# A change to a kernel

A Trainium2 kernel in raw Bass. Each change is traced through the code before it is run; then its result is given, and at the end why.

## The inputs

From the reference program:

~~~python
D_MODEL = 2048
BATCH = 1
SEQ = 256
DEPTH = 1
Q_BLOCK = 128
HEAD_WIDTH = 128
MLA_HEADS = (D_MODEL // 2) // HEAD_WIDTH
MLA_NOPE_DIM = 128
MLA_ROPE_DIM = 64
MLA_V_DIM = 128
MLA_QK_DIM = MLA_NOPE_DIM + MLA_ROPE_DIM
MLA_Q_RANK = 768
MLA_KV_RANK = 512
MLA_WIDTH = MLA_HEADS * MLA_V_DIM
FOX_HEADS = (D_MODEL // 2) // HEAD_WIDTH
FOX_HEAD_DIM = HEAD_WIDTH
FOX_WIDTH = FOX_HEADS * FOX_HEAD_DIM
D_MIX = MLA_WIDTH + FOX_WIDTH
ROPE_THETA = 10000.0
NORM_EPS = 1e-6
IN_SPLITS = (MLA_Q_RANK, MLA_KV_RANK, MLA_ROPE_DIM, MLA_WIDTH,
             FOX_WIDTH, FOX_WIDTH, FOX_WIDTH, FOX_HEADS, FOX_WIDTH)
D_IN = (MLA_Q_RANK + MLA_KV_RANK + MLA_ROPE_DIM + MLA_WIDTH
        + 4 * FOX_WIDTH + FOX_HEADS)
HEAD_DIM = 128
HEADS_PER_GROUP = 4
DILATED_GROUPS = ((128, 1), (512, 4), (2048, 16))
N_ATT_GROUPS = 3
N_ATT_HEADS = N_ATT_GROUPS * HEADS_PER_GROUP
ATT_WIDTH = N_ATT_HEADS * HEAD_DIM
ATT_OUT_WIDTH = HEADS_PER_GROUP * HEAD_DIM
ROPE_DIM = HEAD_DIM // 4
def setup_inputs(seed=0):
    out = dict(first_inputs(seed))
    for name, value in second_inputs(seed + 1).items():
        if name != "x":
            out[name + "_2"] = value
    return out
def setup_inputs(seed=0):
    import zlib
    import numpy as np
    out = dict(_drawn_inputs(seed))
    spreads = {}
    factors = {'g_q_latent': 8.0,
     'g_kv_latent': 5.775,
     'g_post': 3.767,
     'ffn1_norm_2': 3.575,
     'mix_norm_2': 2.919,
     'sg_ln_g_2': 6.772,
     'sg_ln_b_2': 30.933,
     'sg_b_2': 4.781,
     'ffn2_norm_2': 4.054,
     'b_forget': 57.032}
    for name, (base, spread) in spreads.items():
        noise = np.random.default_rng([zlib.crc32(name.encode()), seed]).standard_normal(out[name].shape)
        drawn = base * np.exp(spread * noise) if base else spread * noise
        out[name] = __import__('jax').numpy.asarray(drawn.astype(out[name].dtype))
    for name, factor in factors.items():
        out[name] = (out[name] * factor).astype(out[name].dtype)
    return out
~~~

## The kernel

This version passes the check below. Parts that the changes do not touch are left out, as marked.

~~~python
import math
from contextlib import ExitStack
import concourse.bass as bass
from concourse import mybir
F32 = mybir.dt.float32
F32R = mybir.dt.float32r
I32 = mybir.dt.int32
ACT = mybir.ActivationFunctionType
ALU = mybir.AluOpType
AX = mybir.AxisListType
P = 128
D = 2048
SEQ = 256
HALVES = SEQ // P
W = 512
KD = D // P
CHUNKS = D // W
# ... lines 18 to 23 stand in the diff
HEADS = 8
QK = NOPE + ROPE
FOX = HEADS * P
C_LAT, C_GM = 0, QR + KVR + ROPE
# ... lines 28 to 44 left out
TILES = 2
RING = 4
AHEAD = 3
G_D = KD // TILES
# ... lines 49 to 51 left out
FIRST_UNITS = ([("lat", G_D, W), ("lat", G_D, W), ("lat", G_D, LAT2)]
               + [("uq", QR // P // TILES, W)] * 3 + [("ukv", KVR // P // TILES, W)] * 4
               + [("fox", G_D, W)] * 6 + [("gate", G_D, W)] * 4)
FIRST_GROUPS = sum(g for _, g, _ in FIRST_UNITS)
LAT2_FIRST, LAT2_END = 2 * G_D, 3 * G_D
ALL_GROUPS = (FIRST_GROUPS + CHUNKS * G_D + 2 * (FF_CHUNKS * 2 * G_D + CHUNKS * KF // TILES)
              + 15 * G_D + CHUNKS * (2 * G_D + 2 + 6) + CHUNKS * G_D)
FFN1_READY = 3 + 2 * CHUNKS
FFN2_READY = FFN1_READY + FF_CHUNKS + CHUNKS + 1 + 3 + 2 * CHUNKS
# ... lines 61 to 68 left out
def two_pi_parts():
    rest, parts = 2 * math.pi, []
    for _ in range(4):
# ... lines 72 to 75 left out
def raw_target(group):
    n = 16 * (group // RING + 1)
    if group >= LAT2_FIRST:
        n += 16 * ((min(group, LAT2_END - RING + group % RING) - LAT2_FIRST) // RING + 1)
# ... lines 80 to 86 stand in the diff
        if self.turn is not None and self.adds.get(what):
            v = v + self.turn * (times * self.adds[what] // ring)
        return v
    def loop(self, engine, turns, adds):
        with engine.Fori(0, turns) as i:
            before = dict(self.n)
            self.turn, self.adds = i, adds
            yield i
            for k in self.n:
                assert self.n[k] - before[k] == adds.get(k, 0), k
        for k, v in adds.items():
            self.n[k] += v * (turns - 1)
        self.turn, self.adds = None, {}
def build(nc, x, positions, w_in, w_uq, w_ukv, b_forget, w_out, g_post, ffn1_w_gate_2, ffn1_w_up_2,
# ... lines 101 to 103 left out
    with ctx:
        LINE = 2048
        top = (nc.sbuf_base + LINE - 1) // LINE * LINE
        def place_at(name, shape, dt, offset):
            size = int(np_prod(shape[1:])) * 4
            assert offset + size <= nc.sbuf_usable_end, (name, offset + size, nc.sbuf_usable_end)
            return nc.alloc_sbuf_tensor_at(name, shape, dt, offset=offset), (offset + size + 31) // 32 * 32
        xres, top = place_at("xres", [P, HALVES, D], F32, top)
        act_hi, top = place_at("act_hi", [P, KD, SEQ], F32R, top)
        act_lo, top = place_at("act_lo", [P, KD, SEQ], F32R, top)
        raw, top = place_at("raw", [P, RING, TILES, W], F32, top)
        whi, top = place_at("whi", [P, RING, TILES, W], F32R, top)
        wlo, top = place_at("wlo", [P, RING, TILES, W], F32R, top)
        fix, top = place_at("fix", [P, 544], F32, top)
        ident, mla_mask, tri, inv_freq = fix[:, 0:128], fix[:, 128:384], fix[:, 384:512], fix[:, 512:544]
        gain_rows, top = place_at("gain_rows", [GAIN_ROWS, P], F32, top)
        gains, top = place_at("gains", [P, GAIN_ROWS], F32, top)
        stats, top = place_at("stats", [P, HALVES, 4, 6], F32, top)
        stats2, top = place_at("stats2", [P, HALVES, 4, 6], F32, top)
        moments, top = place_at("moments", [P, len(NORMS), HALVES, 2], F32, top)
        ms, top = place_at("ms", [P, len(NORMS), HALVES], F32, top)
        root, top = place_at("root", [P, len(NORMS), HALVES], F32, top)
        rs, top = place_at("rs", [P, len(NORMS), HALVES], F32, top)
        soft, top = place_at("soft", [P, 4, HALVES], F32, top)
        spare, top = place_at("spare", [P, HALVES], F32, top)
        region = top = (top + LINE - 1) // LINE * LINE
        lat, top = place_at("lat", [P, HALVES, LAT], F32, region)
        kv, top = place_at("kv", [P, HALVES, HEADS * 2 * P], F32, top)
        gpost = kv[:, 0, :]
        gate_tmp = kv[:, 1, 0:HALVES * W].rearrange("p (h n) -> p h n", h=HALVES)
        fox, top = place_at("fox", [P, HALVES, 3 * FOX], F32, top)
        o_sb, top = place_at("o_sb", [P, HALVES, D], F32, top)
        s1, pt1, qkT1 = lat[:, 0, 0:384], lat[:, 0, 384:768], lat[:, 0, 768:768 + 2 * SEQ]
        qrT, top = place_at("qrT", [P, SEQ], F32, top)
        pos_i, top = place_at("pos_i", [P, HALVES], I32, top)
        pos_f, top = place_at("pos_f", [P, HALVES], F32, top)
        angle, top = place_at("angle", [P, 4, HALVES, ROPE // 2], F32, top)
        krT_even = angle[:].rearrange("p a h d -> p (a h d)")
        forget, top = place_at("forget", [P, 8, HALVES, HEADS], F32, top)
        ncT, top = place_at("ncT", [P, SEQ], F32, top)
        ones, top = place_at("ones", [P, P], F32, top)
        bfb, top = place_at("bfb", [P, HEADS], F32, top)
        q_at = (top + LINE - 1) // LINE * LINE
        q, top = place_at("q", [P, HALVES, HEADS * QK], F32, q_at)
        lat_hi, top = place_at("lat_hi", [P, 10, SEQ], F32R, top)
        lat_lo, top = place_at("lat_lo", [P, 10, SEQ], F32R, top)
        krT_odd_at = top
        o_hi, top = place_at("o_hi", [P, KD, SEQ], F32R, q_at)
        o_lo, top = place_at("o_lo", [P, KD, SEQ], F32R, top)
        krT_odd, top = place_at("krT_odd", [P, SEQ], F32, max(top, krT_odd_at))
        q_rope = o_sb[:, :, FOX:FOX + HEADS * ROPE]
        rope_tmp = o_sb[:, 0, 0:4 * HEADS * ROPE // 2].rearrange("p (a h d) -> p a h d", a=4, h=HEADS)
        h_hi, top = place_at("h_hi", [P, KF, SEQ], F32R, region)
# ... lines 157 to 165 stand in the diff
        merged_hi, top = place_at("merged_hi", [P, KD, SEQ], F32R, top)
        merged_lo, top = place_at("merged_lo", [P, KD, SEQ], F32R, top)
        qk2, top = place_at("qk2", [P, HALVES, 2 * ATT_W], F32, region)
        assert top == merged_at
        v2, top = place_at("v2", [P, HALVES, ATT_W], F32, top)
        u2, top = place_at("u2", [P, HALVES, SG_W], F32, top)
        vs2, top = place_at("vs2", [P, HALVES, SG_W], F32, top)
        wsp_raw = u2[:, :, :].rearrange("p h n -> p (h n)")[:, 0:SG_W].rearrange("p (g s) -> p g s", g=SG_GROUPS)
        att_hi, top = place_at("att_hi", [P, PER_GROUP, SEQ], F32R, top)
        att_lo, top = place_at("att_lo", [P, PER_GROUP, SEQ], F32R, top)
        att_o, top = place_at("att_o", [P, HALVES, W], F32, top)
        s2, top = place_at("s2", [P, GROUPS_M, 384], F32, top)
        pt2, top = place_at("pt2", [P, GROUPS_M, 384], F32, top)
        qkT2, top = place_at("qkT2", [P, 2 * SEQ], F32, top)
        wspT, top = place_at("wspT", [P, SG_GROUPS, P], F32, top)
        mfix, top = place_at("mfix", [P, 832], F32, top)
        ln_gb, top = place_at("ln_gb", [P, 3 * HALVES * W], F32, top)
        ln_g, ln_b = ln_gb[:, 0:SG_W], ln_gb[:, SG_W:2 * SG_W]
        sig_a, sig_g, mixed = (ln_gb[:, i * HALVES * W:(i + 1) * HALVES * W].rearrange("p (h n) -> p h n", h=HALVES)
# ... lines 185 to 190 stand in the diff
        o_ps = ctx.enter_context(nc.psum_tensor("o_ps", [P, W], F32))
        def sem(name):
            return ctx.enter_context(nc.semaphore(name))
        raw_in = [sem(f"raw_in{i}") for i in range(RING)]
        hi_ready = sem("hi_ready")
        lo_ready = sem("lo_ready")
        group_used = sem("group_used")
# ... lines 198 to 204 stand in the diff
        x_in = [sem(f"x_in{c}") for c in range(CHUNKS)]
        ident_in, fix_in, rows_in, pos_in = sem("ident_in"), sem("fix_in"), sem("rows_in"), sem("pos_in")
        ones_ready, bias_in = sem("ones_ready"), sem("bias_in")
        ms_ready, root_ready, rs_ready = sem("ms_ready"), sem("root_ready"), sem("rs_ready")
        rope_ready = sem("rope_ready")
        scores_done, scores_used = sem("scores_done"), sem("scores_used")
        max_ready, probs_ready = sem("max_ready"), sem("probs_ready")
        values_done, values_used = sem("values_done"), sem("values_used")
        angle_ready, trig_ready = sem("angle_ready"), sem("trig_ready")
        forget_v, forget_a = sem("forget_v"), sem("forget_a")
        wsp_in, mfix_in, ln_in, gpost_in, gfinal_in = (sem("wsp_in"), sem("mfix_in"), sem("ln_in"),
                                                       sem("gpost_in"), sem("gfinal_in"))
        wsp_ready = sem("wsp_ready")
        final_gained = sem("final_gained")
        ln_centred, ln_done = sem("ln_centred"), sem("ln_done")
        vector_step = sem("vector_step")
        pool_step = sem("pool_step")
        out_ready, out_sent = [sem(f"out_ready{h}") for h in range(HALVES)], sem("out_sent")
        block = ctx.enter_context(nc.Block())
        after_first = FIRST_GROUPS + CHUNKS * G_D
        after_ffn1 = after_first + FF_CHUNKS * 2 * G_D + CHUNKS * KF // TILES
# ... lines 226 to 228 left out
        def _(sp):
            at = Place()
            def load(w, k, col, width=W, extra=None):
                slot = at.n["group"] % RING
                if at.n["group"] >= RING:
                    sp.wait_ge(lo_ready, at.target("group", 1 - RING))
                rows = w[k * TILES * P:(k + 1) * TILES * P, :].rearrange("(t p) n -> p t n", p=P)
                main = width - (HEADS if extra is not None else 0)
                cols = slice(col, col + main) if isinstance(col, int) else bass.ds(col, main)
# ... lines 238 to 273 left out
            for i in at.loop(sp, 4, dict(group=2 * G_D, unit=2)):
# ... lines 275 to 286 left out
            for i in at.loop(sp, CHUNKS - 1, dict(group=2 * G_D + 8, unit=4)):
# ... lines 288 to 291 left out
            assert at.n["group"] == ALL_GROUPS
# ... lines 293 to 299 left out
        def _(pool):
            nc.gpsimd.memset(ones[:], 1.0).then_inc(ones_ready, 1)
            nc.gpsimd.memset(ncT[:], 0.0).then_inc(ones_ready, 1)
# ... lines 303 to 317 stand in the diff
            pool.dma_start(ln_g, sg_ln_g_2[:, :].partition_broadcast(P)).then_inc(ln_in, 16)
            pool.dma_start(ln_b, sg_ln_b_2[:, :].partition_broadcast(P)).then_inc(ln_in, 16)
            pool.wait_ge(ln_in, 32)
            n = 0
            for c in range(SG_W // W):
                cols = slice(c * W, (c + 1) * W)
                pool.wait_ge(ln_centred, c + 1)
                for half in range(HALVES):
                    nc.gpsimd.tensor_tensor(vs2[:, half, cols], vs2[:, half, cols], ln_g[:, cols],
                                            ALU.mult).then_inc(pool_step, 1)
                    n += 1
                    pool.wait_ge(pool_step, n)
# ... lines 330 to 336 stand in the diff
        def _(pe):
            at = Place()
            def groups(count, hi, lo, width=W, k0=0):
                if at.n["unit"] >= 2:
                    pe.wait_ge(acc_free[at.n["unit"] % 2], at.target("unit", 0, 2, 2))
                if at.n["chunk"]:
                    pe.wait_ge(chunk_split, at.target("chunk"))
                pair = acc[at.n["unit"] % 2]
                for j in range(count):
                    slot = at.n["group"] % RING
                    first, final = j == 0, j == count - 1
                    def product(left, right, t, half, start=False, stop=False):
                        k = j * TILES + t
# ... lines 350 to 352 left out
                    pe.wait_ge(hi_ready, at.target("group", 1))
                    for t in range(TILES):
                        for half in range(HALVES):
                            product(hi, whi, t, half, start=first and t == 0)
                    for t in range(TILES):
                        for half in range(HALVES):
                            product(lo, whi, t, half)
                    pe.wait_ge(lo_ready, at.target("group", 1))
                    for t in range(TILES):
                        for half in range(HALVES):
                            last = product(hi, wlo, t, half, stop=final and t == TILES - 1)
                    last.then_inc(group_used, 1)
                    at.n["group"] += 1
                    yield j
                at.n["unit"] += 1
            def job(blocks):
                bank = at.n["job"] % 2
                if at.n["job"] >= 2:
                    pe.wait_ge(tr_free[bank], at.target("job", 0, 1, 2))
                for rows, cols, src in blocks:
                    last = nc.tensor.transpose(tr[bank][0:rows, cols], src, ident[0:src.shape[0], 0:src.shape[0]])
                last.then_inc(tr_done, 1)
                at.n["job"] += 1
            def transpose_chunk(src, col=0, tiles=4, from_input=None):
                if from_input is not None:
                    pe.wait_ge(x_in[from_input], 16)
                else:
                    pe.wait_ge(chunk_ready, at.target("ready", 1))
                    at.n["ready"] += 1
                for b in range(tiles // 2):
                    job([(P, slice(t * SEQ + half * P, t * SEQ + half * P + P),
# ... lines 384 to 403 stand in the diff
            def opening(j, from_input=False):
                if j < CHUNKS:
                    transpose_chunk(xres, j * W, from_input=j if from_input else None)
            def opened(j):
                if j % 2 == 0:
                    later = min(j + 1, CHUNKS) - (j * TILES // 4 + 1)
                    pe.wait_ge(chunk_split, at.n["chunk"] - later)
            def scores(terms_of):
                if at.n["score"]:
                    pe.wait_ge(scores_used, at.n["score"])
                for cols, tok, keys in ((slice(0, 256), slice(P, 2 * P), slice(0, SEQ)),
                                        (slice(256, 384), slice(0, P), slice(0, P))):
                    terms = terms_of(tok, keys)
# ... lines 417 to 420 left out
                at.n["score"] += 1
            def transposed():
                for back in (1, 2):
                    n = at.n["job"] - back
                    pe.wait_ge(tr_free[n % 2], n // 2 + 1)
            def probs(src):
                job([(P, slice(b * P, (b + 1) * P), src[:, b * P:(b + 1) * P]) for b in range(3)])
            def values(sources):
                transposed()
                if at.n["value"]:
                    pe.wait_ge(values_used, at.n["value"])
                for qb, blocks in ((0, ((2, 0),)), (1, ((0, 0), (1, 1)))):
                    terms = [(pT[:, b * P:(b + 1) * P], v[:, kb, :]) for pT, v in sources for b, kb in blocks]
# ... lines 434 to 437 left out
                at.n["value"] += 1
# ... lines 439 to 485 left out
            pe.wait_ge(ident_in, 16)
# ... lines 487 to 512 left out
            def attention_at(n):
# ... lines 514 to 516 left out
                if n == 42:
                    pe.wait_ge(forget_v, 3)
                    pe.wait_ge(fix_in, 16)
                    pe.wait_ge(ones_ready, 2)
                    pe.wait_ge(scores_used, at.n["score"])
# ... lines 522 to 559 left out
            def ffn(first_one):
                if first_one:
                    opening(0)
                    opened(0)
                for j in groups(G_D, act_hi, act_lo):
                    if first_one and j + 1 < G_D:
                        opening(j + 1)
                        opened(j + 1)
                    if not first_one and j == 3:
                        transpose_chunk(xres, 3 * W)
                    if not first_one and j == 5:
# ... lines 571 to 588 stand in the diff
                            chunk_is_split()
            ffn(True)
            for j in groups(G_D, act_hi, act_lo):
                if j == 3:
# ... lines 593 to 595 left out
            for i in at.loop(pe, 4, dict(group=2 * G_D, unit=2)):
# ... lines 597 to 614 left out
            def spatial(b):
                bank = at.n["job"] % 2
                pe.wait_ge(tr_free[bank], at.n["job"] // 2)
# ... lines 618 to 620 left out
                for i in range(2):
                    g = 2 * b + i
                    last = nc.tensor.matmul(tr[bank][:, i * SEQ:(i + 1) * SEQ].rearrange("p (c d) -> p c d", c=2),
                                            wspT[:, g, :], vs2[:, :, g * P:(g + 1) * P], start=(i == 0), stop=True,
                                            skip_group_check=True)
                last.then_inc(tr_done, 1)
# ... lines 627 to 659 left out
        def _(act):
            at = Place()
            def split_hi(n):
# ... lines 663 to 667 left out
                target = raw_target(m)
                if at.turn is not None:
                    target = target + at.turn * (16 * at.adds["group"] // RING)
                act.wait_ge(raw_in[slot], target)
                if m >= RING:
                    act.wait_ge(group_used, at.target("group", n + 1 - RING))
                nc.scalar.activation(whi[:, slot, :, 0:width], raw[:, slot, :, 0:width],
                                     ACT.Copy).then_inc(hi_ready, 1)
            def groups(count):
                for j in range(count):
                    split_hi(AHEAD)
                    at.n["group"] += 1
                    yield j
                at.n["unit"] += 1
            def unit_ready():
                act.wait_ge(group_used, at.target("group"))
            def pair():
                return acc[at.n["unit"] % 2], acc_free[at.n["unit"] % 2]
            def chunk_hi(hi, tile, gain=None, tiles=4):
                for b in range(tiles // 2):
                    bank = at.n["job"] % 2
                    act.wait_ge(tr_done, at.target("job", 1))
                    if gain is None:
                        first = tile + 2 * b
                        cols = slice(first, first + 2) if isinstance(first, int) else bass.ds(first, 2)
                        last = nc.scalar.activation(
                            hi[:, cols, :], tr[bank][:].rearrange("p (t n) -> p t n", t=2), ACT.Copy)
                    else:
                        for t in range(2):
                            k = 2 * b + t
                            last = nc.scalar.activation(hi[:, tile + k, :], tr[bank][:, t * SEQ:(t + 1) * SEQ],
                                                        ACT.Copy, scale=gains[:, gain + k:gain + k + 1])
                    last.then_inc(tr_hi, 1)
# ... lines 701 to 706 stand in the diff
            def take_root(norm):
                n = NORMS.index(norm)
                act.wait_ge(ms_ready, n + 1)
# ... lines 710 to 715 left out
            def copy_out(dest, cols, norm, width=W):
                unit_ready()
                a, free = pair()
                nc.scalar.activation(dest[:, 0, cols], a[:, 0, 0:width], ACT.Copy,
# ... lines 720 to 728 left out
            def job_out(dest, src_cols, rows=P):
                bank = at.n["job"] % 2
                act.wait_ge(tr_done, at.n["job"] + 1)
                nc.scalar.activation(dest, tr[bank][0:rows, src_cols], ACT.Copy).then_inc(tr_free[bank], 1)
                at.n["job"] += 1
            def softmax(src_of, scale):
                at.n["value"] += 1
                act.wait_ge(max_ready, at.n["value"])
# ... lines 737 to 741 left out
            act.dma_start(fix[:, 0:P], fixed[:, 0:P]).then_inc(ident_in, 16)
            act.dma_start(fix[:, P:544], fixed[:, P:544]).then_inc(fix_in, 16)
# ... lines 744 to 746 left out
            act.wait_ge(tr_free[0], 1)
# ... lines 748 to 821 left out
            for c in range(4):
                for j in groups(G_D):
                    attention_at(n)
                    n += 1
                    if c and j == 3:
                        chunk_hi(o_hi, 4 * (c - 1))
                    if j == 7:
                        if c:
                            act.wait_ge(chunk_ready, at.n["ready"])
# ... lines 831 to 835 left out
            for c in range(CHUNKS):
                for j in groups(G_D):
                    if c == 0 and j == 0:
                        attention_at(n)
                    if c == 0 and j == 3:
                        chunk_hi(o_hi, 12)
# ... lines 842 to 844 left out
            def ffn(norm, first_one):
                gain = GAINS[norm]
                if first_one:
                    opening(0, gain)
                for j in groups(G_D):
                    if first_one and j + 1 < G_D:
                        opening(j + 1, gain)
                    if not first_one and j == 3:
                        chunk_hi(act_hi, 12, gain + 12)
                    if j == 6:
                        take_root(norm)
                    if j == 7:
                        norm_ready(norm)
# ... lines 858 to 867 stand in the diff
                        pass
# ... lines 869 to 878 stand in the diff
            ffn("ffn1", True)
            for j in groups(G_D):
                if j == 3:
                    chunk_hi(act_hi, 12, GAINS["mix"] + 12)
# ... lines 883 to 890 left out
            for i in at.loop(act, 2, dict(group=2 * G_D, unit=2)):
                for c in range(2):
                    for j in groups(G_D):
                        if j == 7:
                            copy_out(qk2, bass.ds(i * (2 * W) + (c + 2) * W, W), "mix")
# ... lines 896 to 900 left out
            for c in range(6):
                for j in groups(G_D):
                    if c == 0 and j in (1, 3, 5):
                        at.n["job"] += 1
                    for where, step, h, g in MIX_STEPS:
# ... lines 906 to 909 left out
                        elif step == "scores" and g == GROUPS_M - 1:
                            softmax((s2[:, :, 256:384], s2[:, :, 0:256]), MIX_SCALE)
                        elif step == "probs":
# ... lines 913 to 960 left out
        def _(dve):
# ... lines 962 to 967 left out
            def split_lo(n):
# ... lines 969 to 973 left out
                dve.wait_ge(hi_ready, at.target("group", n + 1))
                nc.vector.tensor_tensor(wlo[:, slot, :, 0:width], raw[:, slot, :, 0:width],
                                        whi[:, slot, :, 0:width].bitcast(F32), ALU.subtract).then_inc(lo_ready, 1)
            def groups(count):
                for j in range(count):
                    split_lo(AHEAD)
                    at.n["group"] += 1
                    yield j
                at.n["unit"] += 1
            def unit_ready():
                dve.wait_ge(group_used, at.target("group"))
            def pair():
                return acc[at.n["unit"] % 2], acc_free[at.n["unit"] % 2]
            def chunk_lo(hi, lo, tile, gain=None, tiles=4):
                for b in range(tiles // 2):
                    bank = at.n["job"] % 2
                    dve.wait_ge(tr_hi, at.target("chunk_job", 1))
                    if gain is None:
                        first = tile + 2 * b
                        cols = slice(first, first + 2) if isinstance(first, int) else bass.ds(first, 2)
                        last = nc.vector.tensor_tensor(
                            lo[:, cols, :], tr[bank][:].rearrange("p (t n) -> p t n", t=2),
                            hi[:, cols, :].bitcast(F32), ALU.subtract)
                    else:
                        for t in range(2):
                            k = 2 * b + t
                            last = nc.vector.scalar_tensor_tensor(
                                lo[:, tile + k, :], tr[bank][:, t * SEQ:(t + 1) * SEQ], gains[:, gain + k:gain + k + 1],
                                hi[:, tile + k, :].bitcast(F32), ALU.mult, ALU.subtract)
                    last.then_inc(tr_free[bank], 1)
                    at.n["job"] += 1
                    at.n["chunk_job"] += 1
                dve.wait_ge(tr_free[bank], at.target("job", -1, 1, 2) + 1)
                dve.sem_inc(chunk_split, 1)
# ... lines 1008 to 1013 stand in the diff
            def row_stats(dest, chunk, src, half):
                return nc.vector.bn_stats(dest[:, half, chunk, :], src)
            def mean_square(norm, source, count, eps, centred=False):
# ... lines 1017 to 1043 left out
            def job_out(dest, src_cols, rows=P, factor=None):
                bank = at.n["job"] % 2
                dve.wait_ge(tr_done, at.n["job"] + 1)
                if factor is None:
                    last = nc.vector.tensor_copy(dest, tr[bank][0:rows, src_cols])
                else:
                    last = nc.vector.tensor_scalar(dest, tr[bank][0:rows, src_cols], factor, None, ALU.mult)
                last.then_inc(tr_free[bank], 1)
# ... lines 1052 to 1062 left out
            def masked_scores(dest, mask, add=None):
                dve.wait_ge(scores_done, at.n["score"] + 1)
# ... lines 1065 to 1071 left out
            def row_max(blocks, axis, scale):
                dve.wait_ge(scores_used, at.n["score"])
# ... lines 1074 to 1077 left out
            def values_out(dest, col):
                at.n["value"] += 1
                dve.wait_ge(probs_ready, at.n["value"])
                settled(nc.vector.reciprocal(soft[:, 3, :], soft[:, 2, :]))
                dve.wait_ge(values_done, at.n["value"])
# ... lines 1083 to 1086 left out
            def add_residual(c, factor):
# ... lines 1088 to 1092 left out
                dve.wait_ge(free, at.target("unit", 0, 2, 2) + 2)
                for half in range(HALVES):
                    last = row_stats(stats, c, xres[:, half, cols], half)
                last.then_inc(chunk_ready, 1)
            at.n["job"] += 1
            dve.wait_ge(tr_free[0], 1)
# ... lines 1099 to 1109 left out
            for j in groups(G_D):
# ... lines 1111 to 1119 left out
                if j == 7:
# ... lines 1121 to 1123 left out
                    dve.sem_inc(chunk_ready, 1)
            sin, cos = angle[:, 2], angle[:, 3]
            for j in groups(G_D):
                if j == 0:
                    dve.wait_ge(pos_in, 16)
                    dve.wait_ge(fix_in, 16)
# ... lines 1130 to 1150 left out
                if j == 7:
                    copy_out(lat, slice(W, 2 * W), "pre")
                    dve.wait_ge(acc_free[1], 2)
                    dve.sem_inc(chunk_ready, 1)
            for j in groups(G_D):
# ... lines 1156 to 1165 left out
                if j == 7:
                    copy_out(lat, slice(2 * W, LAT), "pre", LAT2)
                    dve.wait_ge(acc_free[0], 4)
                    dve.sem_inc(chunk_ready, 1)
# ... lines 1170 to 1181 left out
            for c in range(4):
                for j in groups(KVR // P // TILES):
# ... lines 1184 to 1199 left out
                    if (c, j) == (3, 0):
# ... lines 1201 to 1203 left out
                        bank = at.n["job"] % 2
                        dve.wait_ge(tr_done, at.n["job"] + 1)
                        nc.vector.tensor_copy(krT_even[0:ROPE, :], tr[bank][0:ROPE, 0:SEQ])
                        nc.vector.tensor_copy(krT_odd[ROPE:P, :], tr[bank][ROPE:P, SEQ:2 * SEQ]).then_inc(tr_free[bank], 1)
# ... lines 1208 to 1210 left out
            def attention_at(n):
# ... lines 1212 to 1226 left out
                if n == 40:
# ... lines 1228 to 1234 left out
                    dve.sem_inc(forget_v, 1)
                if n == 41:
# ... lines 1237 to 1242 left out
                    nc.vector.scalar_tensor_tensor(lf, z, 0.0, r, ALU.min, ALU.subtract).then_inc(forget_v, 1)
                if n == 42:
                    dve.wait_ge(scores_done, at.n["score"] + 1)
# ... lines 1246 to 1248 left out
                    dve.wait_ge(scores_used, at.n["score"])
                    dve.sem_inc(forget_v, 1)
# ... lines 1251 to 1263 left out
            def gate_chunk(c):
                u = 16 + c
                unit_out(u)
                dve.wait_ge(values_used, at.n["value"])
                cols = slice(c * W, (c + 1) * W)
                nc.vector.tensor_tensor(o_sb[:, :, cols], o_sb[:, :, cols], gate_tmp, ALU.mult).then_inc(chunk_ready, 1)
# ... lines 1270 to 1312 left out
            def post_chunk(c):
# ... lines 1314 to 1317 left out
                last.then_inc(chunk_ready, 1)
# ... lines 1319 to 1323 left out
            def ffn(norm, first_one):
                gain = GAINS[norm]
                if first_one:
# ... lines 1327 to 1331 left out
                for j in groups(G_D):
                    if first_one and j + 1 < CHUNKS:
# ... lines 1334 to 1336 left out
                    if first_one and j in (4, 5):
                        if j == 4:
                            dve.wait_ge(chunk_ready, at.n["ready"])
                        residual_stats(j - 4)
                    if not first_one and j == 3:
                        chunk_lo(act_hi, act_lo, 12, gain + 12)
# ... lines 1343 to 1345 left out
                def gated():
                    norm_ready(norm)
                    unit_ready()
                    dve.wait_ge(acc_free[(at.n["unit"] - 1) % 2], at.target("unit", -1, 2, 2) + 2)
                    a, free = pair()
                    for half in range(HALVES):
                        last = nc.vector.scalar_tensor_tensor(h_sb[:, half, :], a[:, half, :], scaled(norm, half),
# ... lines 1353 to 1376 stand in the diff
                            if not first_one:
                                if c == 0:
                                    dve.wait_ge(gfinal_in, 16)
                                dve.wait_ge(chunk_ready, at.n["ready"] + c + 1)
# ... lines 1381 to 1385 left out
            for j in groups(G_D):
                if j == 3:
                    chunk_lo(act_hi, act_lo, 12, GAINS["mix"] + 12)
# ... lines 1389 to 1397 left out
            for i in at.loop(dve, 2, dict(group=2 * G_D, unit=2)):
                for c in range(2):
                    for j in groups(G_D):
                        if j == 7:
                            copy_out(qk2, bass.ds(i * (2 * W) + (c + 2) * W, W), "mix")
# ... lines 1403 to 1410 left out
            for c in range(6):
                for j in groups(G_D):
# ... lines 1413 to 1424 left out
                    if c == 0 and j in (1, 3, 5):
                        bank = at.n["job"] % 2
                        g = 4 * (j // 2)
                        dve.wait_ge(tr_done, at.n["job"] + 1)
                        last = nc.vector.tensor_tensor(wspT[:, g:g + 4, :], tr[bank][:].rearrange("p (g t) -> p g t", g=4),
                                                       tri.unsqueeze(1).to_broadcast([P, 4, P]), ALU.mult)
                        last.then_inc(tr_free[bank], 1)
                        dve.wait_ge(tr_free[bank], at.n["job"] // 2 + 1)
                        dve.sem_inc(wsp_ready, 1)
                        at.n["job"] += 1
                    for where, step, h, g in MIX_STEPS:
# ... lines 1436 to 1443 left out
                        else:
                            values_out(att_o, h * P)
                            if h == PER_GROUP - 1:
                                dve.wait_ge(values_used, at.n["value"])
                                dve.sem_inc(chunk_ready, 1)
# ... lines 1449 to 1466 left out
            def spatial(b):
                bank = at.n["job"] % 2
                dve.wait_ge(tr_done, at.n["job"] + 1)
# ... lines 1470 to 1478 left out
                last.then_inc(tr_free[bank], 1)
                if b % 2:
                    dve.wait_ge(tr_free[bank], at.n["job"] // 2 + 1)
                    dve.sem_inc(chunk_ready, 1)
                at.n["job"] += 1
            def merge_chunk(first_one, i=None):
# ... lines 1485 to 1494 left out
                for j in groups(2):
                    if first_one and j == 0:
                        chunk_lo(sg_hi, sg_lo, 8)
                    if j == 1:
                        unit_ready()
                        dve.wait_ge(acc_free[(at.n["unit"] - 1) % 2], at.target("unit", -1, 2, 2) + 2)
# ... lines 1501 to 1504 left out
                for j in groups(6):
                    if j == 5:
                        unit_ready()
                        dve.wait_ge(acc_free[(at.n["unit"] - 1) % 2], at.target("unit", -1, 2, 2) + 2)
                        dve.wait_ge(acc_free[at.n["unit"] % 2], at.target("unit", -2, 2, 2) + 2)
                        a, free = pair()
                        nc.vector.tensor_tensor(sig_g, a[:], sig_g, ALU.mult).then_inc(free, 2)
                        dve.wait_ge(free, at.target("unit", 0, 2, 2) + 2)
                        nc.vector.tensor_tensor(mixed, mixed, sig_g, ALU.add).then_inc(chunk_ready, 1)
# ... lines 1514 to 1558 left out
        before = (s >= t) if d == 1 else ((t - s) % d == 0)
# ... lines 1560 to 1583 left out
        args.append(nc.dram_tensor(name, a.shape, mybir.dt.from_np(a.dtype), kind="ExternalInput").ap())
# ... lines 1585 to 1588 left out
~~~

## The check

Each version is built for the chip and then run in the instruction-level simulator with its race detector on. The run must end, and the outputs must be finite and agree with the reference within bounds. A version can fail by a data race, a semaphore race, a deadlock, NaN or inf, wrong values, a read of memory that it has not written, or a refusal by the build. The simulator fills memory that was never written with NaN and refuses most reads of bytes that still belong to an earlier tile.

## Change 1, to the kernel above

~~~diff
--- before.py
+++ after.py
@@ -18,6 +18,9 @@
 FF = 5632
 KF = FF // P
 FF_CHUNKS = FF // W
+QUAD = 32
+QUADS = P // QUAD
+TURN = HALVES * W // QUADS
 EPS_RMS = 1e-6
 EPS_LN = 1e-5
 QR, KVR, ROPE, NOPE = 768, 512, 64, 128
@@ -80,7 +83,7 @@
     return n
 class Place:
     def __init__(self):
-        self.n = dict(group=0, unit=0, job=0, chunk=0, ready=0, score=0, value=0, copied=0)
+        self.n = dict(group=0, unit=0, job=0, chunk=0, ready=0, score=0, value=0, turn=0)
         self.turn, self.adds = None, {}
     def target(self, what, more=0, times=1, ring=1):
         v = times * ((self.n[what] + more) // ring)
@@ -157,9 +160,10 @@
         h_lo, top = place_at("h_lo", [P, KF, SEQ], F32R, top)
         g_sb, top = place_at("g_sb", [P, HALVES, W], F32, top)
         h_sb, top = place_at("h_sb", [P, HALVES, W], F32, top)
-        h_copy, _ = place_at("h_copy", [P, HALVES, W], F32R, top)
+        h_turned, h_back = top, top + QUADS * TURN * 4
+        h_turned, _ = place_at("h_turned", [P, QUADS, TURN], F32, h_turned)
+        h_back, _ = place_at("h_back", [P, QUADS, TURN], F32, h_back)
         gfinal, top = place_at("gfinal", [P, D], F32, top)
-        ident_copy, top = place_at("ident_copy", [P, P], F32R, top)
         sg_hi, top = place_at("sg_hi", [P, SG_GROUPS, SEQ], F32R, region)
         sg_lo, top = place_at("sg_lo", [P, SG_GROUPS, SEQ], F32R, top)
         merged_at = top
@@ -185,6 +189,7 @@
                                for i in range(3))
         mix_tmp = s2[:, :, :].rearrange("p g n -> p (g n)")
         mix_tmp2 = pt2[:, :, :].rearrange("p g n -> p (g n)")
+        h_dram = nc.dram_tensor("h_dram", (P, QUADS, TURN), F32, kind="Internal").ap()
         acc = [ctx.enter_context(nc.psum_tensor(f"acc{i}", [P, HALVES, W], F32)) for i in range(2)]
         tr = [ctx.enter_context(nc.psum_tensor(f"tr{i}", [P, W], F32)) for i in range(2)]
         s_ps = ctx.enter_context(nc.psum_tensor("s_ps", [P, W], F32))
@@ -198,7 +203,7 @@
         acc_free = [sem(f"acc_free{i}") for i in range(2)]
         chunk_ready = sem("chunk_ready")
         chunk_split = sem("chunk_split")
-        ident_copied, h_copied = sem("ident_copied"), sem("h_copied")
+        h_left, h_landed = sem("h_left"), sem("h_landed")
         tr_done = sem("tr_done")
         tr_hi = sem("tr_hi")
         tr_free = [sem(f"tr_free{i}") for i in range(2)]
@@ -303,15 +308,16 @@
             pool.dma_start(bfb[:], b_forget[:, :].partition_broadcast(P)).then_inc(bias_in, 16)
             pool.wait_ge(values_done, HEADS)
             pool.dma_start(gpost[:], g_post[:, :].partition_broadcast(P)).then_inc(gpost_in, 16)
-            def copy_h_chunks(ready):
-                pool.dma_start(ident_copy[:], ident.bitcast(F32R)).then_inc(ident_copied, 16)
+            blocks = h_dram.rearrange("(a j) q r -> q j a r", a=QUADS)
+            def exchange_h_chunks(ready, done):
                 for i in range(FF_CHUNKS):
                     pool.wait_ge(chunk_ready, ready + i + 1)
-                    pool.dma_start(h_copy[:], h_sb[:].bitcast(F32R)).then_inc(h_copied, 16)
-            pool.wait_ge(fix_in, 16)
-            pool.wait_ge(ident_in, 16)
+                    pool.dma_start(h_dram, h_turned[:]).then_inc(h_left, 16)
+                    pool.wait_ge(h_left, 16 * (done + i + 1))
+                    for quad in range(QUADS):
+                        pool.dma_start(h_back[quad * QUAD:(quad + 1) * QUAD], blocks[quad]).then_inc(h_landed, 16)
             pool.wait_ge(group_used, after_first)
-            copy_h_chunks(FFN1_READY)
+            exchange_h_chunks(FFN1_READY, 0)
             pool.wait_ge(group_used, after_ffn1)
             pool.dma_start(wsp_raw, sg_w_2.rearrange("g t s -> t g s")).then_inc(wsp_in, 16)
             pool.dma_start(mfix[:], mix_fixed).then_inc(mfix_in, 16)
@@ -330,7 +336,7 @@
                     nc.gpsimd.tensor_tensor(vs2[:, half, cols], vs2[:, half, cols], ln_b[:, cols],
                                             ALU.add).then_inc(ln_done, 1)
             pool.wait_ge(group_used, after_mixer)
-            copy_h_chunks(FFN2_READY)
+            exchange_h_chunks(FFN2_READY, FF_CHUNKS)
             pool.wait_ge(group_used, ALL_GROUPS - CHUNKS * KF // TILES + 8)
             pool.dma_start(gfinal[:], final_norm_2[:, :].partition_broadcast(P)).then_inc(gfinal_in, 16)
         @block.tensor
@@ -384,20 +390,8 @@
                           src[:, half, col + (2 * b + t) * P:col + (2 * b + t + 1) * P])
                          for t in range(2) for half in range(HALVES)])
                 at.n["chunk"] += 1
-            def transpose_h():
-                pe.wait_ge(h_copied, at.target("copied", 1, 16))
-                at.n["copied"] += 1
+            def h_turns():
                 at.n["ready"] += 1
-                for b in range(2):
-                    bank = at.n["job"] % 2
-                    pe.wait_ge(tr_free[bank], at.target("job", 0, 1, 2))
-                    for t in range(2):
-                        for half in range(HALVES):
-                            last = nc.tensor.transpose(
-                                tr[bank][:, t * SEQ + half * P:t * SEQ + half * P + P].bitcast(F32R),
-                                h_copy[:, half, (2 * b + t) * P:(2 * b + t + 1) * P], ident_copy[:])
-                    last.then_inc(tr_done, 1)
-                    at.n["job"] += 1
                 at.n["chunk"] += 1
             def chunk_is_split():
                 pe.wait_ge(chunk_split, at.target("chunk"))
@@ -571,18 +565,17 @@
                         chunk_is_split()
                 for j in groups(G_D, act_hi, act_lo):
                     pass
-                pe.wait_ge(ident_copied, 16 if first_one else 32)
-                for i in at.loop(pe, FF_CHUNKS - 1, dict(group=2 * G_D, unit=2, job=2, chunk=1, ready=1, copied=1)):
+                for i in at.loop(pe, FF_CHUNKS - 1, dict(group=2 * G_D, unit=2, chunk=1, ready=1)):
                     for j in groups(G_D, act_hi, act_lo):
                         if j == 3:
-                            transpose_h()
+                            h_turns()
                     for j in groups(G_D, act_hi, act_lo):
                         pass
                 for c in range(CHUNKS):
                     for j in groups(KF // TILES, h_hi, h_lo):
                         if j == 3:
                             if c == 0:
-                                transpose_h()
+                                h_turns()
                             elif first_one:
                                 transpose_chunk(xres, (c - 1) * W)
                         if c == 0 and j == KF // TILES - 3:
@@ -701,6 +694,18 @@
                     at.n["job"] += 1
                 at.n["chunk"] += 1
                 at.n["ready"] = at.n["chunk"] - CHUNKS
+            def h_half(tile, half):
+                cols = slice(tile, tile + 4) if isinstance(tile, int) else bass.ds(tile, 4)
+                return (h_hi[:, cols, half * P:(half + 1) * P].rearrange("p k (a i) -> p k a i", a=QUADS),
+                        h_back[:].rearrange("p a (h k i) -> p h k a i", h=HALVES, k=4)[:, half])
+            def turned_hi(tile):
+                act.wait_ge(h_landed, at.target("turn", 1, 16 * QUADS))
+                at.n["turn"] += 1
+                for half in range(HALVES):
+                    hi, back = h_half(tile, half)
+                    nc.scalar.activation(hi, back, ACT.Copy).then_inc(tr_hi, 1)
+                at.n["chunk"] += 1
+                at.n["ready"] = at.n["chunk"] - CHUNKS
             def opening(j, gain):
                 if j < CHUNKS:
                     chunk_hi(act_hi, 4 * j, gain + 4 * j)
@@ -858,10 +863,10 @@
                         activate(g_sb, ACT.Silu, norm)
                 for j in groups(G_D):
                     pass
-                for i in at.loop(act, FF_CHUNKS - 1, dict(group=2 * G_D, unit=2, job=2, chunk=1, ready=1)):
+                for i in at.loop(act, FF_CHUNKS - 1, dict(group=2 * G_D, unit=2, chunk=1, ready=1, turn=1)):
                     for j in groups(G_D):
-                        if j == 3:
-                            chunk_hi(h_hi, i * 4)
+                        if j == 5:
+                            turned_hi(i * 4)
                         if j == 7:
                             activate(g_sb, ACT.Silu, norm)
                     for j in groups(G_D):
@@ -869,10 +874,10 @@
                 next_gain = GAINS["mix"]
                 for c in range(CHUNKS):
                     for j in groups(KF // TILES):
+                        if c == 0 and j == 5:
+                            turned_hi(KF - 4)
                         if j == 3:
-                            if c == 0:
-                                chunk_hi(h_hi, KF - 4)
-                            elif first_one:
+                            if c and first_one:
                                 chunk_hi(act_hi, 4 * (c - 1), next_gain + 4 * (c - 1))
                         if not first_one and c == CHUNKS - 1 and j == KF // TILES - 3:
                             load_root_table()
@@ -1008,6 +1013,21 @@
                 at.n["chunk"] += 1
                 at.n["ready"] = at.n["chunk"] - CHUNKS
             at.n["chunk_job"] = 0
+            def turned_lo(tile):
+                cols = slice(tile, tile + 4) if isinstance(tile, int) else bass.ds(tile, 4)
+                dve.wait_ge(h_landed, at.target("turn", 1, 16 * QUADS))
+                at.n["turn"] += 1
+                for half in range(HALVES):
+                    dve.wait_ge(tr_hi, at.target("chunk_job", 1))
+                    at.n["chunk_job"] += 1
+                    tok = slice(half * P, (half + 1) * P)
+                    last = nc.vector.tensor_tensor(
+                        h_lo[:, cols, tok].rearrange("p k (a i) -> p k a i", a=QUADS),
+                        h_back[:].rearrange("p a (h k i) -> p h k a i", h=HALVES, k=4)[:, half],
+                        h_hi[:, cols, tok].bitcast(F32).rearrange("p k (a i) -> p k a i", a=QUADS), ALU.subtract)
+                last.then_inc(chunk_split, 1)
+                at.n["chunk"] += 1
+                at.n["ready"] = at.n["chunk"] - CHUNKS
             def opening(j, gain):
                 if j < CHUNKS:
                     chunk_lo(act_hi, act_lo, 4 * j, gain + 4 * j)
@@ -1353,24 +1373,26 @@
                                                               g_sb[:, half, :], ALU.mult, ALU.mult)
                         last.then_inc(free, 1)
                     dve.wait_ge(free, at.target("unit", 0, 2, 2) + 2)
-                    dve.sem_inc(chunk_ready, 1)
+                    nc.vector.transpose(h_turned[:].rearrange("p q (m i) -> p m q i", i=QUAD),
+                                        h_sb[:].rearrange("p h (k q j) -> p (h k) q j", q=QUADS, j=QUAD)
+                                        ).then_inc(chunk_ready, 1)
                 for j in groups(G_D):
                     if j == 7:
                         gated()
-                for i in at.loop(dve, FF_CHUNKS - 1, dict(group=2 * G_D, unit=2, job=2, chunk=1, chunk_job=2, ready=1)):
+                for i in at.loop(dve, FF_CHUNKS - 1, dict(group=2 * G_D, unit=2, chunk=1, chunk_job=2, ready=1, turn=1)):
                     for j in groups(G_D):
-                        if j == 3:
-                            chunk_lo(h_hi, h_lo, i * 4)
+                        if j == 5:
+                            turned_lo(i * 4)
                     for j in groups(G_D):
                         if j == 7:
                             gated()
                 next_gain = GAINS["mix"]
                 for c in range(CHUNKS):
                     for j in groups(KF // TILES):
+                        if c == 0 and j == 5:
+                            turned_lo(KF - 4)
                         if j == 3:
-                            if c == 0:
-                                chunk_lo(h_hi, h_lo, KF - 4)
-                            elif first_one:
+                            if c and first_one:
                                 chunk_lo(act_hi, act_lo, 4 * (c - 1), next_gain + 4 * (c - 1))
                         if j == KF // TILES - 1:
                             add_residual(c, 0.5)
~~~

### Trace

1. The diff in order.
 - Constants `QUAD`=32, `QUADS`=4, `TURN`=2*512/4=256.
 - `Place`: counter `copied` becomes `turn`.
 - SBUF: `h_copy` and `ident_copy` go. `h_turned` and `h_back`, each [128,4,256] F32, arrive beside `gfinal`.
 - DRAM: `h_dram` is added.
 - Semaphores: `ident_copied`, `h_copied` become `h_left`, `h_landed`.
 - Pool: one store of `h_turned`, then four loads into `h_back` per chunk.
 - PE: the transposes of h vanish; only counters stay, and `job=2` leaves the loop.
 - ACT: `turned_hi` at j==5 replaces `chunk_hi` at j==3.
 - DVE: `turned_lo` at j==5. `gated` now ends with a `transpose` that increments `chunk_ready`.

2. Does the data mapping hold? In `gated`, input `(h k) q j` and output `p m q i` are both [128,8,4,32]. The Trainium skill's page on VectorE says its transpose works on 32×32 blocks. So `h_turned[32a+j, q, 32m+i] = h[32a+i, m, 32q+j]`. `blocks[quad]` gives `h_back[32q+j, a, r] = h_turned[32a+j, q, r]`. Reading `p a (h k i) -> p h k a i` puts feature 128k+32q+j on partition 32q+j, and token 32a+i of the half at column half*128+32a+i. That is the `h_hi` layout. Both operands are F32 in SBUF. Values are right.

3. Counters. `target("turn", 1, 64)` gives 64*(n+1) plus turn*64: 64 on trip 0, 384 on trip 5, 640 on trip 9, and 704 after the loop. The pool adds 4*16 per chunk, so the counts match. In the second FFN n starts at 11: 768 first, 1408 last. `h_left` waits are 16 to 176, then 192 to 352, also matching. `tr_hi` gets one increment per half, two per chunk, matching `chunk_job=2`. The removed jobs number 2*11=22 per FFN, even, so transpose bank parity stays. PE, ACT and DVE all drop them, and nothing increments `tr_done` or `tr_free` for them.

4. Could the j==5 position hang? PE's second unit waits at entry for the new `chunk_split`. DVE reaches j==5 after splitting local group 8, which needs ACT's high part of group 8. ACT needs `group_used` of groups 0 to 4, all in the first unit, which PE runs without that chunk. `h_landed` depends on `chunk_ready` from the preceding `gated`. No cycle. At c==0 PE checks the split after j==19, and groups 20 and 21 hold tiles 40 to 43, the last chunk.

5. Reuse within the loop. Is `h_turned` rewritten while being stored? DVE passes `h_landed` for chunk i before `gated` i+1, and the pool issued those loads only after `h_left`. Ordered. Is `h_dram` overwritten under a load? The next store waits for `chunk_ready` of i+1, which follows DVE's wait on all 64 of `h_landed`. Ordered. Is `h_back` overwritten under a reader? DVE has waited for both `tr_hi` increments, so ACT has finished. DVE's own reads precede the transpose that raises `chunk_ready`, and that page's strict FIFO queue and pipeline drain cover them. Closed.

6. `g_sb`: the next `activate` at j==7 once followed a wait through PE's transposes. Now ACT's `h_landed` wait at j==5 implies the pool saw `chunk_ready`, which DVE raises after reading `g_sb`. `h_sb` is read by the transpose only after `dve.wait_ge(free, ...)`, and is written next after the `h_landed` wait. Both hold.

7. Placement. `h_turned` sits at T to T+4096 and `h_back` at T+4096 to T+8192, both with `_` for the returned top. Then `gfinal, top = place_at("gfinal", [P, D], F32, top)` takes T to T+2048*4 = T+8192. `gfinal` therefore covers both buffers. The size of the FFN layout falls by `ident_copy`, so space is no issue. The question is when `gfinal` is loaded.

8. The load follows `pool.wait_ge(group_used, ALL_GROUPS - CHUNKS * KF // TILES + 8)`. CHUNKS*KF//TILES = 4*44//2 = 88, so the wait is met when groups 0 to 7 of unit c=0 are used. Before, the overlapped `h_copy` was read by PE at j==3, ahead of group 4 on the same engine, so eight groups covered it. Now the readers are `turned_hi(KF - 4)` and `turned_lo(KF - 4)` on ACT and DVE at j==5.

9. Does group 7 on PE imply that those reads are over? PE needs `hi_ready` and `lo_ready` for group 7. `groups` calls `split_lo(AHEAD)` with AHEAD=3 before each yield: j=0 splits group 3, j=4 splits group 7, j=5 splits group 8, and only then does `turned_lo` run. ACT is the same. Group 7 needs only the work of j=4, before either engine waits on `h_landed`. The first later evidence is group 9, split at j=6. A count of 8 gives no ordering.

10. Does another chain close it? PE's entry to c=0 waits `chunk_split` for the ten earlier chunks, since `h_turns()` for the last chunk comes at j==3 of that unit. The 11th is checked only after j==19. `acc_free` for c=0 concerns the gate unit two back, not `turned_lo`. The pool's last trip issues four loads into `h_back` and never waits on `h_landed`. Its `h_left` wait covers only the store, so the `h_turned` half of `gfinal` is safe.

11. So the `gfinal` DMA has no order against the four last loads into T+4096 to T+8192, a write against writes. It also has none against the ACT and DVE reads of those bytes. Coming from the same pool queue does not help: the skill's DMA page states that two DMAs through one engine or queue are not ordered, and only the completion semaphore gives order. The first FFN has no such load; the fault is in the second.

12. Weighing: layout, counts, hang freedom and loop reuse hold. The unordered overlap of `gfinal` and `h_back` is present in the dependency structure on every schedule. Wrong values would need it to strike in time, and the detector should meet it first. The forecast is a data race on the SBUF bytes of `h_back`, at the final-norm gain load.

Verdict before the run: it fails with a data race (chance of passing: 6 in 100).

### Result

The version failed with a data race.

~~~text
RaceCondition: Single-core race (core 0)
WRITE(gfinal_90) without proper synchronization with prior op READ(h_back_89) which is DVE instruction #1475, but this WRITE is only synchronized with DVE instructions through #1473. The current op is SDMA packets on SWDGE queue 0 (qPoolDynamic) engines 0,1,2,3,4,5,6,7,8,9,10,11,12,13,14,15 (#116 on engine 0).
Prior Instruction I-15504 : DVE TensorTensor wait:S[tr_hi]>=104 out=[dt.float32r@h_lo_85_set+10240:[[11264, 128], [256, 4], [1, 128]]] in=[dt.float32@h_back_89_set:[[1024, 128], [32, 4], [256, 4], [1, 32]], dt.float32@h_hi_84_set+10240:[[11264, 128], [256, 4], [1, 128]]] op=AluOpType.subtract 
Current Instruction I-1749 :  PL DMACopy wait:S[group_used]>=849 out=[dt.float32@gfinal_90_set:[[2048, 128], [1, 2048]]] in=[dt.float32@in_final_norm_2_set:[[0, 128], [1, 2048]]] queue=qPoolDynamic mode=Copy oob_is_err=True cce_op=AluOpType.bypass single_packet=False ant_dge_precooked=False  update:S[gfinal_in]+=16
~~~

## Trying a fix

Step 9 found it. `group_used>=849` counts local groups 0 to 7, while DVE #1475, the first half of `turned_lo(KF - 4)`, reads `h_back_89` after group 8's split. A count two higher reaches group 9, split on ACT and DVE after their reads.

~~~diff
--- before.py
+++ after.py
@@ -338,5 +338,5 @@
             pool.wait_ge(group_used, after_mixer)
             exchange_h_chunks(FFN2_READY, FF_CHUNKS)
-            pool.wait_ge(group_used, ALL_GROUPS - CHUNKS * KF // TILES + 8)
+            pool.wait_ge(group_used, ALL_GROUPS - CHUNKS * KF // TILES + 10)
             pool.dma_start(gfinal[:], final_norm_2[:, :].partition_broadcast(P)).then_inc(gfinal_in, 16)
         @block.tensor
~~~

Group 9 needs `hi_ready` and `lo_ready` increments issued at j==6, behind both engines' reads of `h_back`; those reads waited for all four loads, so the writes are ordered too. The wait becomes 851. DVE needs `gfinal_in` only at j==21, so no cycle appears, and no space changes. What remains is a fault hidden behind this late one, such as wrong values from the transpose mapping, which the traced layout argues against. Chance of passing: 89 in 100.

The patched version passed the check.

The run confirms that two more used groups order the `gfinal` load behind the last `h_back` reads, and that no deadlock or wrong value was hidden behind the race; the patched version was not run on a chip. The patch cures the fault. A count of 9 would reach only group 8, split before the reads. The patch gives up two groups of the load's head start and no part of the change.

## Why change 1 failed

The rule is in the code: a used group proves only the work of ACT and DVE that PE's waits reach. Here, for the last chunk of h, that is their work up to that group's split, and the split runs `AHEAD` groups in front. Before the change PE itself read `h_copy` at j==3, before group 4, so eight used groups covered it.

A chip could be harmed as well, since the Trainium skill's architecture overview says the engines synchronize only through semaphores, nothing in the failing version makes the load wait for that DVE read, and a late read would take gain values as h. Harm on a chip: not run.

The trace in hindsight. The forecast of the trace was right. Steps 7 and 9 decided it and hold. Recounted: 88 groups in the down projection, `h_landed` 64 to 704 and 768 to 1408, 22 removed jobs per FFN.

One step has a false attribution. Step 5 says "that page's strict FIFO queue", meaning the VectorE page; the strict FIFO statement is on the PSUM and TensorE pages.

The failing run confirms the DVE read against the `gfinal` write. Step 11's other pairs, the four loads and the ACT reads, are not named by the message; they follow from the code. Step 6's order for `g_sb` and `h_sb` is not contradicted by the patched version's pass.

To carry over. When a change moves a buffer's last readers to another engine or to a later loop step, recheck every wait that guards reuse of its bytes, counting the lookahead (`AHEAD`) between the awaited group and the new reader.
